# A change to a kernel

A Trainium2 kernel in raw Bass. Each change is traced through the code before it is run; then its result is given, and at the end why.

## The inputs

From the reference program:

~~~python
D_MODEL = 1024
BATCH = 1
SEQ = 512
DEPTH = 1
S5_GROUP = 16
S5_WIDTH = D_MODEL // 2
S5_GROUPS = S5_WIDTH // S5_GROUP
S5_STATE = 64
S5_DT_MIN = 0.001
S5_DT_MAX = 0.1
GLA_HEADS = 4
GLA_VAL_WIDTH = D_MODEL // 2
GLA_DV = GLA_VAL_WIDTH // GLA_HEADS
GLA_DK = GLA_DV // 2
GLA_KEY_WIDTH = GLA_HEADS * GLA_DK
GLA_GATE_RANK = 16
GLA_TAU = 16.0
GLA_CHUNK = 64
D_FF = ((8 * D_MODEL // 3 + 255) // 256) * 256
EPS = 1e-6
IN_SIZES = (S5_WIDTH, GLA_KEY_WIDTH, GLA_KEY_WIDTH, GLA_VAL_WIDTH, GLA_VAL_WIDTH,
            GLA_GATE_RANK, D_MODEL, D_MODEL)
IN_COLS = sum(IN_SIZES)
_first_inputs = first_inputs
_narrow_inputs = first_inputs
LRU_WIDTH = D_MODEL * 5 // 4
LRU_HEADS = 10
LRU_HEAD_DIM = LRU_WIDTH // LRU_HEADS
LRU_C = 8.0
LRU_CONV = 4
POOL_WIDTH = D_MODEL
POOL_WINDOWS = (2, 4, 8, 16)
POOL_GROUPS = len(POOL_WINDOWS)
POOL_GROUP_DIM = POOL_WIDTH // POOL_GROUPS
N_BRANCHES = 2
IN_WIDTH = LRU_WIDTH + POOL_WIDTH + N_BRANCHES * D_MODEL
FFN_CONV = 3
def setup_inputs(seed=0):
    out = dict(first_inputs(seed))
    for name, value in second_inputs(seed + 1).items():
        if name != "x":
            out[name + "_2"] = value
    return out
def setup_inputs(seed=0):
    import zlib
    import numpy as np
    out = dict(_drawn_inputs(seed))
    spreads = {}
    factors = {'s5_glu_b': 3.228,
     'g_mix_2': 8.0,
     'w_in_2': 8.0,
     'b_gate_2': 64.0,
     'conv_a_w_2': 64.0,
     'conv_a_b_2': 64.0,
     'wa_f_2': 64.0,
     'ba_f_2': 64.0,
     'wx_f_2': 64.0,
     'bx_f_2': 64.0,
     'lam_f_2': 64.0,
     'wa_b_2': 64.0,
     'ba_b_2': 64.0,
     'wx_b_2': 64.0,
     'bx_b_2': 64.0,
     'lam_b_2': 64.0,
     'w_pool_2': 8.0,
     'b_pool_2': 64.0,
     'pool_scale_2': 8.0,
     'p_a_2': 64.0,
     'p_b_2': 8.0,
     'w_out_2': 8.0,
     'g_ffn_2': 8.0,
     'w_up_2': 8.0,
     'conv_f_w_2': 8.0,
     'conv_f_b_2': 64.0,
     'w_down_2': 8.0}
    for name, (base, spread) in spreads.items():
        noise = np.random.default_rng([zlib.crc32(name.encode()), seed]).standard_normal(out[name].shape)
        drawn = base * np.exp(spread * noise) if base else spread * noise
        out[name] = __import__('jax').numpy.asarray(drawn.astype(out[name].dtype))
    for name, factor in factors.items():
        out[name] = (out[name] * factor).astype(out[name].dtype)
    return out
~~~

## The kernel

This version passes the check below. Parts that the changes do not touch are left out, as marked.

~~~python
import numpy as np
import concourse.bass as bass
from concourse import mybir
from contextlib import ExitStack
F32 = mybir.dt.float32
F32R = mybir.dt.float32r
U32 = mybir.dt.uint32
ALU = mybir.AluOpType
ACT = mybir.ActivationFunctionType
P = 128
S = 512
D = 1024
# ... lines 13 to 33 left out
DV, DK, CHUNK = 128, 64, 64
NCH = S // CHUNK
PAIRS = S // P
# ... lines 37 to 47 left out
EDGE = max(WINDOWS) // 2
# ... lines 49 to 57 left out
    at = head_step(h)
    return M2["wp"][0] + 1 + at // KD, at % KD
def unit_begins(i):
    at = KD * (i - M2["wp"][0] - 1)
# ... lines 62 to 66 left out
        self.sem, self.base, self.local, self.turn, self.per = sem, 0, 0, None, 0
# ... lines 68 to 75 left out
    before = [t.base + t.local for t in tallies]
# ... lines 77 to 79 left out
        t.per = t.base - b
# ... lines 81 to 88 left out
    before = [t.base + t.local for t in tallies]
# ... lines 90 to 92 left out
        t.per = t.base - b
# ... lines 94 to 101 left out
    at, out = 0, {}
# ... lines 103 to 115 left out
def build(nc, A, out):
    ctx = ExitStack()
    with ctx:
        def sem(name):
            return ctx.enter_context(nc.semaphore(name))
# ... lines 121 to 134 left out
        ut = put("ut", [P, 2, S])
# ... lines 136 to 140 left out
        causal = put("causal", [P, P])
# ... lines 142 to 198 left out
        ek = put("ek", [P, 2, S], at=at_kb(0))
        q_heads = put("q_heads", [P, 2, 2, S], at=at_kb(4))
        q_f, eq = q_heads[:, 0, :, :], q_heads[:, 1, :, :]
        k_f = put("k_f", [P, 2, S], at=at_kb(12))
        v_t = put("v_t", [P, PAIRS, 4 * DV], at=at_kb(16))
        r_f = put("r_f", [P, 4, S], at=at_kb(24))
        st = put("st", [P, 2, NCH + 1, DV], at=at_kb(32))
        decay = put("decay", [P, 2, NCH], at=at_kb(100))
        kend_t = put("kend_t", [P, PAIRS, 2, P], at=at_kb(102))
        s_t = put("s_t", [P, 2, 4, P], at=at_kb(106))
# ... lines 209 to 237 left out
        bank = [ctx.enter_context(nc.psum_tensor(f"bank{i}", [P, S], F32)) for i in range(4)]
        xb_all = ctx.enter_context(nc.psum_tensor("xb", [P, 4, S], F32))
        DB = [bank[0:2], bank[2:4]]
        XB = [xb_all[:, i, :] for i in range(4)]
# ... lines 242 to 321 left out
        masked = sem("masked")
        dstate_out = sem("dstate_out")
        state_in = sem("state_in")
        o_out = sem("o_out")
        o_kept = sem("o_kept")
# ... lines 327 to 362 left out
        def pool_banks(nb):
            return XB[0:2], XB[2:4], DB[(nb + M2["wp"][0]) % 2], XB[0:2]
# ... lines 365 to 369 left out
        def _(sp):
# ... lines 371 to 388 left out
            def trig_to_dram():
                sp.wait_ge(trig_ready, 4)
                for m in range(4):
                    at = 2 * STEP5 * P
                    js = slice(4 * m, 4 * m + 4)
# ... lines 394 to 437 left out
            def mixer1(nb):
# ... lines 439 to 442 left out
                def table(m):
                    sp.dma_start(tab[m][:, :], tab_kept[m]).then_inc(tab_in[m], 16)
                    for i in range(4):
                        rows = slice(F5 * i, F5 * (i + 1))
                        sp.dma_start(kw5[m][rows, :, rows],
                                     taps_kept[rows, m, :].rearrange("p (d f) -> p d f", f=F5)).then_inc(tab_in[m], 16)
# ... lines 449 to 487 left out
            def first_loads(src):
                for q in range(4):
                    cols = slice(q * S, (q + 1) * S)
# ... lines 491 to 505 left out
            for t in range(2):
                tok = slice(t * S // 2, (t + 1) * S // 2)
                for k, n in STORES[t]:
                    sp.wait_ge(out_ready, KD * t + k + n)
                    sp.dma_start(out[k * P:(k + n) * P, tok].rearrange("(m p) s -> p m s", p=P), x[:, k:k + n, tok])\
# ... lines 511 to 513 left out
        def _(pool):
            steps = Tally(pool_step)
            def then(ins):
                ins.then_inc(pool_step, 1)
                pool.wait_ge(pool_step, steps.step())
# ... lines 519 to 538 left out
            then(pool.memset(causal[:, :], 1.0))
            then(pool.affine_select(out=causal[:, :], in_=causal[:, :], compare_op=ALU.is_ge, fill=0.0, base=0,
                                    pattern=[[1, P]], channel_multiplier=-1))
            pool.memset(causal[0:CHUNK, CHUNK:P], 0.0)
# ... lines 543 to 552 left out
        def _(act):
            def high(nb, it, width):
# ... lines 555 to 558 left out
                act.activation(whi[s][:, 0:width], raw[s][:, 0:width], ACT.Copy).then_inc(w_hi, 1)
# ... lines 560 to 564 left out
            def then(ins):
                ins.then_inc(act_step, 1)
                act.wait_ge(act_step, steps.step())
# ... lines 568 to 577 left out
            def turn_sines(g):
                act.wait_ge(turned, g + 1)
                act.wait_ge(trig_ready, g)
                act.activation(turn_s[:, :], ut[:, 0, :], ACT.Sin, scale=float(np.pi))
                then(act.activation(turn_c[:, :], ut[:, 0, :], ACT.Abs))
                act.activation(turn_c[:, :], turn_c[:, :], ACT.Sin, scale=-float(np.pi), bias=half_pi)
                act.activation(turn_q[:, :], turn_s[:, :], ACT.Square, scale=float(np.sqrt(2.0))).then_inc(sines, 1)
            def row_dt():
                act.wait_ge(row_in, 16)
                act.activation(lam_row[:, 2, :], lam_row[:, 2, :], ACT.Exp).then_inc(row_exp, 1)
            def row_angles():
                act.wait_ge(row_ready, 2)
                act.activation(lam_row[:, 0, :], lam_row[:, 0, :], ACT.Exp)
                act.activation(row_c[:, :], ut[:, 1, :], ACT.Sin, scale=0.5)
                then(act.activation(row_d[:, :], ut[:, 1, :], ACT.Abs))
                act.activation(row_d[:, :], row_d[:, :], ACT.Sin, scale=-0.5, bias=half_pi).then_inc(row_sines, 1)
            def keep_taps():
                act.wait_ge(taps_done, 1)
                act.activation(taps[:, :, :], XB[2], ACT.Copy).then_inc(taps_kept_in, 1)
            def mixer1(nb):
                widths = 16 * [UNIT] + 10 * [4 * 2 * P] + 4 * [UNIT]
                def bank_of(i, m):
                    return DB[(nb + i) % 2][m][:, :]
                def log_gate():
                    for m in range(2):
                        act.wait_ge(z_neg, m + 1)
                        b = VECS["gla_a_up_b"] + m
                        last = act.activation(lt[:, m, :], XB[m][:, :], ACT.Abs, bias=vec[:, b:b + 1])
                    then(last)
                    then(act.activation(lt[:, :, :], lt[:, :, :], ACT.Exp, scale=-1.0))
                    act.activation(lt[:, :, :], lt[:, :, :], ACT.Ln, bias=ones[:, 0:1]).then_inc(ln_out, 1)
                def decays():
                    act.wait_ge(bcum, 2)
                    act.wait_ge(spilled, 16 * KD)
                    act.activation(eq[:, :, :], la[:, :, :], ACT.Exp, scale=1.0 / 16)
                    act.activation(ek[:, :, :], la[:, :, :], ACT.Exp, scale=-1.0 / 16).then_inc(exps_out, 1)
                def decay_rest():
                    act.wait_ge(rest_ready, 1)
                    act.activation(lt[:, :, :], lt[:, :, :], ACT.Exp, scale=1.0 / 16).then_inc(rest_exp, 1)
                def keep_kend():
                    act.wait_ge(kend_out, 1)
                    for half in range(2):
                        act.activation(kend_t[:, 2 * half:2 * half + 2, :, :], XB[half][:, :], ACT.Copy)\
                            .then_inc(kend_in, 1)
                def keep_o(p):
# ... lines 623 to 630 stand in the diff
                def sigmoids(u):
                    act.wait_ge(gates_in, u + 1)
                    g, n = (gate_s, u) if u < 4 else (gate_g, u - 4)
                    act.activation(g[:, 2 * n:2 * n + 2, :], g[:, 2 * n:2 * n + 2, :], ACT.Sigmoid)\
                        .then_inc(gate_ready, 1)
                def gelu_z(m):
                    act.wait_ge(y5_out, m + 1)
                    act.activation(z_f[:, m, :].rearrange("p (c s) -> p s c", s=STEP5),
                                   XB[2].rearrange("p (s c) -> p s c", s=STEP5), ACT.Gelu_apprx_tanh)\
                        .then_inc(z_act, 1)
                def high_z(m):
                    act.wait_ge(o_out, PAIRS)
                    act.wait_ge(yg_ready, PAIRS)
                    act.wait_ge(z_act, m + 1)
                    act.activation(z_hi[:, m, :], z_f[:, m, :], ACT.Copy).then_inc(z_high, 1)
                def high_mix(u):
                    for m in range(2 * u, 2 * u + 2):
                        act.wait_ge(mix_sum, m + 1)
                        act.activation(mix_hi_1[:, m, :], gate_s[:, m, :], ACT.Copy).then_inc(mix_high, 1)
                def glu(u):
                    i = M1["glu"] + u
                    act.wait_ge(pe_done, nb + i + 1)
                    for m in range(2):
                        if u:
                            act.wait_ge(glu_used, m + 1)
                        b = VECS["s5_glu_b"] + 2 * u + m
                        a = act.activation(ut[:, m, :], bank_of(i, m), ACT.Sigmoid, bias=vec[:, b:b + 1])
                        a.then_inc(glu_act, 1)
                jobs = {1: [guess_roots], 2: [log_gate], 4: [decays], 7: [decay_rest],
                        M1["r"] + 2: [lambda: silu_r(0)], M1["r"] + 3: [lambda: silu_r(1)]}
                for u in range(8):
                    jobs.setdefault(M1["gs"] + u + 2, []).append(lambda u=u: sigmoids(u))
                jobs[PAIR_FIRST + 1].insert(0, keep_kend)
                for p in range(PAIRS):
                    at = jobs[PAIR_FIRST + 1 + p]
                    at.insert(len(at) - 1, lambda p=p: keep_o(p))
                    at.insert(len(at) - 1, guess_roots)
                for m, i in enumerate(DRIVE5):
                    jobs.setdefault(i + 2, []).insert(0, lambda m=m: gelu_z(m))
                for m in range(4):
                    jobs.setdefault(M1["pgla"] + m, []).append(lambda m=m: high_z(m))
                for u in range(2):
                    jobs.setdefault(M1["glu"] + u + 1, []).append(lambda u=u: glu(u))
                for u in range(4):
                    jobs.setdefault(M1["ps5"] + u + 2, []).append(lambda u=u: high_mix(u))
# ... lines 676 to 679 left out
            def mixer2(nb):
# ... lines 681 to 688 left out
                def lru_functions(h):
# ... lines 690 to 695 left out
                    for n, (name, dst) in enumerate((("ba", ut), ("bx", lru_i[:, q, :, :]))):
                        for d in range(2):
                            c = VECS[name + "_" + "fb"[d] + "_2"] + h
                            last = act.activation(dst[:, d, :], XB[2 * d + n][:, :], ACT.Tanh, scale=0.5,
# ... lines 700 to 704 left out
                    for n, func, dst, ready in ((1, ACT.Exp, lru_a, lru_exp), (0, ACT.Tanh, lru_v, lru_th)):
                        for d in range(2):
                            c = d * HEADS + h
                            last = act.activation(dst[:, q, d, :], ut[:, d, :], func, scale=lam[:, n, c:c + 1],
# ... lines 709 to 805 left out
            def final_gains():
                def gain(m, tok):
                    c = VECS["g_final_2"] + m
                    act.activation(x[:, m, tok], x[:, m, tok], ACT.Identity, scale=vec[:, c:c + 1]).then_inc(gained, 1)
                halves = [slice(t * S // 2, (t + 1) * S // 2) for t in range(2)]
                act.wait_ge(acc_ready, ACC_BEFORE_LAST + 1)
                for m in range(KD - 2):
                    gain(m, slice(0, S))
# ... lines 814 to 820 left out
            def first_high():
                act.dma_start(vec[:, 0:KD], A["vec"][:, 0:KD]).then_inc(vec_first, 16)
                act.wait_ge(vec_first, 16)
                act.activation(first_gain[:, :], vec[:, VECS["ffn1_norm"]:VECS["ffn1_norm"] + KD], ACT.Copy)\
                    .then_inc(gain_kept, 1)
                act.wait_ge(gain_kept, 1)
                for k in range(KD):
# ... lines 828 to 830 left out
                    if k % 2 == 0:
                        q = k // 2
                        cols = slice(q * S, (q + 1) * S)
                        act.wait_ge(piece_in[q], 16)
                        act.activation(whi[0][:, cols], raw[0][:, cols], ACT.Copy)\
                            .then_inc(piece_hi if q < 3 else w_hi, 1)
            def first_square(k0, k1):
                for k in range(k0, k1):
                    act.activation(first_squares[:, k, :], x[:, k, :], ACT.Square).then_inc(first_sq, 1)
# ... lines 840 to 848 left out
        def _(pe):
# ... lines 850 to 854 left out
            def first_unit():
                w = whi[0], wlo[0]
                for k in range(KD):
# ... lines 858 to 861 left out
                    cols = [slice((2 * k + m) * P, (2 * k + m + 1) * P) for m in range(2)]
# ... lines 863 to 897 left out
            def unit(nb, it, K, M, hi, lo, ready=None, between={}):
# ... lines 899 to 902 left out
                for k in range(K):
# ... lines 904 to 907 left out
                    for m in range(M):
                        at = (k * M + m) * P
                        last = product(DB[s][m][:, :], (whi[s], wlo[s]), slice(at, at + P),
# ... lines 911 to 914 left out
            def sum_squares(accs=(acc,)):
                pe.wait_ge(acc_ready, nacc.step())
                for n, a in enumerate(accs):
                    for c in range(4):
                        last = pe.matmul(XB[0][F5 * c:F5 * (c + 1), n * P:(n + 1) * P], ones[:, 0:F5],
# ... lines 920 to 922 left out
            def spread_roots(width=P, columns=False, at=0):
                pe.wait_ge(roots_made, n_made.step())
                for c in range(4):
                    row = slice(F5 * c, F5 * c + 1)
                    last = pe.matmul(xb_all[:, c, at:at + width], ones[row, :], roots[row, 0:width], start=True, stop=True)
                if columns:
                    last = pe.matmul(XB[0][:, 2 * P:2 * P + 4], roots[:, 0:P], ident[:, ::F5], start=True, stop=True)
# ... lines 930 to 936 left out
            def build_taps():
                pe.wait_ge(read_ready, STEP5 + 1)
                for j in range(T5):
                    m, rows = j // 4, slice(F5 * (j % 4), F5 * (j % 4 + 1))
                    for part in range(2):
                        last = pe.matmul(XB[2][rows, m * P:(m + 1) * P], b_in[:, part, j, :],
                                         read_all[:, 0:STEP5, part, j, :], start=part == 0, stop=part == 1)
                last.then_inc(taps_done, 1)
            def last_pair(nb, tiles):
                for t in range(2):
                    tok = slice(t * S // 2, (t + 1) * S // 2)
                    for j in range(2):
# ... lines 949 to 952 left out
                        for k in range(tiles):
# ... lines 954 to 959 left out
                            last = product(DB[s][t][:, 0:S // 2], (whi[s], wlo[s]), slice(k * P, (k + 1) * P),
                                           hhi[:, k, tok], hlo[:, k, tok], k == 0, k == tiles - 1)
                        last.then_inc(tail_out, 1)
                half_sums(1, sq, last_sq, n_sq)
                for _ in range(IDLE):
                    pe.matmul(XB[0][:, P:2 * P], ident[:, :], ident[:, :], start=True, stop=True)
                half_spread(1)
            n_sq = Tally(last_sq)
            def half_sums(t, src, ready, tally):
                pe.wait_ge(ready, tally.step())
                for c in range(2 * t, 2 * t + 2):
                    at = c if src is acc else 4 + c
                    last = pe.matmul(XB[2 * t][:, at:at + 1], src[:, c * P:(c + 1) * P], ones[:, 0:1],
                                     start=True, stop=True)
                last.then_inc(sums_out, 1)
            def half_spread(t):
                pe.wait_ge(rs_ready, n_root.step())
                for c in range(2 * t, 2 * t + 2):
                    last = pe.matmul(XB[2 * t + 1][:, c * P:(c + 1) * P],
                                     nstat[:, c:c + 1].broadcast_to([P, P]), ident[:, :], start=True, stop=True)
# ... lines 980 to 1009 left out
                        rolled(pe, KD // 2 - 1, down_turn, [])
                        last_pair(nb + KD - 2, tiles)
                    else:
                        rolled(pe, KD // 2, down_turn, [])
                    nb += KD
                    hs[0] += tiles
                us[0] += KD
            def mixer1(nb):
                def a_up():
                    pe.wait_ge(aup_in, 16)
                    pe.wait_ge(alow_ready, 1)
                    for m in range(2):
                        last = pe.matmul(XB[m][:, :], aup[:, m * P:(m + 1) * P], alow[:, :], start=True, stop=True)
                    last.then_inc(aup_out, 1)
                def a_low():
                    pe.wait_ge(low_ready, 1)
                    pe.wait_ge(roots_used, 1)
                    for r in range(2):
                        for j in range(4):
                            at = 4 * r + j
                            last = pe.matmul(XB[3][F5 * j:F5 * (j + 1), :], low_w[:, at * F5:(at + 1) * F5],
                                             x[:, at, :], start=r == 0, stop=r == 1)
                    last.then_inc(alow_out, 1)
                def v_unit(i, side):
                    s = (nb + i) % 2
                    pe.wait_ge(w_lo, nb + i + 1)
                    pe.wait_ge(evac[s], (nb + i) // 2)
                    for t in range(PAIRS):
                        dst = DB[s][t // 2][:, (t % 2) * 2 * P:(t % 2 + 1) * 2 * P]
                        tok = slice(t * P, (t + 1) * P)
                        for k in range(KD):
                            if (t * KD + k) % 4 == 0:
                                for job in side.get((t * KD + k) // 4, ()):
                                    job()
                            cols = slice(k * 2 * P, (k + 1) * 2 * P)
                            pe.matmul(dst, uhi[:, k, tok], whi[s][:, cols], start=k == 0, stop=False)
                            pe.matmul(dst, uhi[:, k, tok], wlo[s][:, cols], start=False, stop=False)
                            last = pe.matmul(dst, ulo[:, k, tok], whi[s][:, cols], start=False, stop=k == KD - 1)
                    last.then_inc(pe_done, 1)
                def turn_kend():
                    pe.wait_ge(gla_in, 1)
                    for p in range(PAIRS):
                        for g in range(2):
                            at = ((p % 2) * 2 + g) * P
                            last = pe.transpose(XB[p // 2][:, at:at + P], k_f[:, g, p * P:(p + 1) * P], ident[:, :])
# ... lines 1055 to 1073 stand in the diff
                    pe.wait_ge(kend_in, 2)
                    for c in range(2):
                        rows_t = slice(c * CHUNK, (c + 1) * CHUNK)
                        for h in range(4):
                            g, rows = head(h)
                            last = pe.matmul(XB[c][rows, g * P:(g + 1) * P],
# ... lines 1080 to 1100 stand in the diff
                    for h in range(4):
                        last = pe.matmul(XB[0][F5 * h:F5 * (h + 1), 2 * P:3 * P], ones[:, 0:F5],
                                         ut[:, 1, h * P:(h + 1) * P], start=True, stop=True)
                    last.then_inc(sums_out, 1)
                def o_spread(p):
                    spread_roots(at=2 * P)
                def drive(m):
                    pe.wait_ge(tab_in[m], 80)
                    s = (nb + M1["s5"] + m // 2) % 2
                    pe.wait_ge(evac[s], (nb + M1["s5"] + m // 2) // 2 + 1)
                    if m == 0:
                        pe.wait_ge(z_neg, 2)
                        pe.wait_ge(ln_out, 1)
                    else:
                        pe.wait_ge(bu_read, m)
                        pe.wait_ge(z_act, m)
                    for part in range(2):
                        for s in range(STEP5):
                            at = (2 * s + part) * P
                            for i in range(4):
                                rows = slice(F5 * i, F5 * (i + 1))
                                last = pe.matmul(XB[i][:, part * C5:(part + 1) * C5], tab[m][rows, at:at + P],
                                                 s5in[m][rows, s, :], start=s == 0, stop=s == STEP5 - 1)
                    last.then_inc(bu_out, 1)
                def read_out(m):
                    pe.wait_ge(kw_ready, m + 1)
                    pe.wait_ge(bu_read, m + 1)
                    for d in range(STEP5):
                        pe.matmul(XB[2][:, d * C5:S], kw5[m][:, d, :], s5in[m][:, 0:STEP5 - d, :],
                                  start=d == 0, stop=False)
                    pe.wait_ge(state_ready, m + 1)
                    for k in range(STEP5):
                        for part in range(2):
                            for i in range(4):
                                rows = slice(F5 * i, F5 * (i + 1))
                                at = 2 * STEP5 * P + 2 * S + (2 * k + part) * P + F5 * i
                                last = pe.matmul(XB[2][rows, k * C5:(k + 1) * C5], tab[m][:, at:at + F5],
                                                 state5[m % 2][:, part, i, :], start=False,
                                                 stop=k == STEP5 - 1 and part == 1)
                    last.then_inc(y5_out, 1)
                gla_slots = (4, scores), (5, state_steps), (7, outputs), (8, o_sums), (11, o_spread)
                between = {i: {} for i in range(M1_UNITS)}
                between[0][5] = [sum_squares]
                between[0][7] = [lambda: spread_roots(columns=True)]
                between[1] = {0: [a_low], 4: [a_up]}
# ... lines 1146 to 1168 left out
            for _ in range(STILL):
                pe.matmul(XB[0][:, 0:P], zeros[:, :], zeros[:, :], start=True, stop=True)
            pe.wait_ge(const_made, 1)
            def mixer2(nb):
                def head_gates(h):
# ... lines 1174 to 1180 left out
                    for n in range(4):
                        last = pe.matmul(XB[n][:, :], wg[q][:, n, :], xa[:, h, :],
                                         start=True, stop=True)
                    last.then_inc(lru_out, 1)
                def pool_unit(i):
# ... lines 1186 to 1188 left out
                    for g in range(4):
                        if g == 3:
                            pe.wait_ge(wp_read, 1)
                        for k in range(2):
                            pe.wait_ge(pooled, 2 * g + k + 1)
                            for m in range(2):
                                at = ((2 * g + k) * 2 + m) * P
                                last = product(pool_banks(nb)[g][m][:, :], (whi[s], wlo[s]), slice(at, at + P),
# ... lines 1197 to 1226 left out
        def _(dve):
            steps = Tally(dve_step)
            def then(ins):
                ins.then_inc(dve_step, 1)
                dve.wait_ge(dve_step, steps.step())
# ... lines 1232 to 1254 left out
            def root_mean(at=0, over=D):
                dve.wait_ge(sums_out, n_norm.step())
                dve.tensor_scalar(mean[:, 0:P], XB[0][:, at:at + P], 1.0 / over, EPS, ALU.mult, ALU.add)\
# ... lines 1258 to 1272 left out
            def keep_inverse(inv):
                then(dve.tensor_copy(by_chunk(inv[:, :]), xb_all[:, :, 0:P]))
            def norm_x(gain, ready):
                for k in range(KD):
                    xk = by_chunk(x[:, k, :])
                    dve.scalar_tensor_tensor(out=xk, in0=xk, scalar=col(gain, k), in1=xb_all[:, :, P:2 * P],
# ... lines 1279 to 1297 left out
            def turn(g):
                js = slice(4 * g, 4 * g + 4)
                steps_b = steps4[:, :].unsqueeze(1).broadcast_to([P, 4, C5])
                hi, lo = (v5[:, n, js].unsqueeze(2).broadcast_to([P, 4, C5]) for n in (12, 13))
                a, b = (ut[:, n, :].rearrange("p (j c) -> p j c", j=4) for n in range(2))
# ... lines 1303 to 1308 left out
            def trig(g):
                dve.wait_ge(sines, g + 1)
                js = slice(4 * g, 4 * g + 4)
# ... lines 1312 to 1317 left out
            def row_steps():
                tt, ts, stt = dve.tensor_tensor, dve.tensor_scalar, dve.scalar_tensor_tensor
                n, th = ut[:, 0, :], ut[:, 1, :]
# ... lines 1321 to 1328 left out
            def row_factors():
                tt, ts, stt = dve.tensor_tensor, dve.tensor_scalar, dve.scalar_tensor_tensor
                dve.wait_ge(row_sines, 1)
                then(tt(out=ut[:, 0, :], in0=row_c[:, :], in1=row_c[:, :], op=ALU.mult))
                stt(out=ut[:, 1, :], in0=row_c[:, :], scalar=2.0, in1=row_d[:, :], op0=ALU.mult, op1=ALU.mult)
                then(ts(ut[:, 0, :], ut[:, 0, :], -2.0, 1.0, ALU.mult, ALU.add))
                tt(out=lam_row[:, 1, :], in0=ut[:, 0, :], in1=lam_row[:, 0, :], op=ALU.mult)
                then(tt(out=lam_row[:, 2, :], in0=ut[:, 1, :], in1=lam_row[:, 0, :], op=ALU.mult))
            def drive_power(s):
# ... lines 1338 to 1342 left out
                tt(out=ut[:, 0, :], in0=im, in1=ai, op=ALU.mult)
                tt(out=drive_all[:, s, 1, :], in0=re, in1=ai, op=ALU.mult)
                then(tt(out=ut[:, 1, :], in0=im, in1=ar, op=ALU.mult))
                then(tt(out=drive_all[:, s, 0, :], in0=drive_all[:, s, 0, :], in1=ut[:, 0, :], op=ALU.subtract))
                tt(out=drive_all[:, s, 1, :], in0=drive_all[:, s, 1, :], in1=ut[:, 1, :], op=ALU.add)\
                    .then_inc(drive_ready, 1)
                dve.wait_ge(drive_ready, STEP5 - 1 - s)
            def read_power(k):
                tt = dve.tensor_tensor
                def v(n):
                    return v5[:, n, :].unsqueeze(2).broadcast_to([P, T5, F5])
                t0, t1 = (ut[:, n, :].rearrange("p (j f) -> p j f", j=T5) for n in range(2))
# ... lines 1355 to 1439 left out
            def last_pair(nb):
                tt, ts, stt = dve.tensor_tensor, dve.tensor_scalar, dve.scalar_tensor_tensor
                def add_in(t, j):
                    m, tok = KD - 2 + j, slice(t * S // 2, (t + 1) * S // 2)
                    dve.wait_ge(tail_out, 2 * t + j + 1)
                    then(tt(out=x[:, m, tok], in0=DB[(nb + j) % 2][t][:, 0:S // 2], in1=x[:, m, tok], op=ALU.add))
                    square = tt(out=sq[:, tok], in0=x[:, m, tok], in1=x[:, m, tok], op=ALU.mult)
                    if j:
                        square.then_inc(last_sq, 1)
                    else:
                        then(square)
                        tt(out=acc[:, tok], in0=acc[:, tok], in1=sq[:, tok], op=ALU.add).then_inc(acc_ready, 1)
                def part_means(t):
                    dve.wait_ge(sums_out, n_norm.step())
                    ts(nstat[:, 4 + 2 * t:6 + 2 * t], XB[2 * t][:, 2 * t:2 * t + 2], 1.0 / D, EPS, ALU.mult, ALU.add)
                def half_root(t):
                    dve.wait_ge(sums_out, n_norm.step())
                    stt(out=nstat[:, 2 * t:2 * t + 2], in0=XB[2 * t][:, 4 + 2 * t:6 + 2 * t], scalar=1.0 / D,
                        in1=nstat[:, 4 + 2 * t:6 + 2 * t], op0=ALU.mult, op1=ALU.add).then_inc(rt_ready, 1)
                def scaled(t, m0, m1):
                    tok = slice(t * S // 2, (t + 1) * S // 2)
                    xs = x[:, m0:m1, tok]
                    root = XB[2 * t + 1][:, tok].unsqueeze(1).broadcast_to([P, m1 - m0, S // 2])
# ... lines 1463 to 1482 left out
            def gained_low():
                dve.wait_ge(low_in, 16)
                gain = vec[:, VECS["mix_norm"]:VECS["mix_norm"] + KD].unsqueeze(2).broadcast_to([P, KD, F5])
# ... lines 1486 to 1586 left out
            def mixer2(nb):
# ... lines 1588 to 1600 left out
                def conv_in(u):
                    i = M2["ua"][u]
                    done(i)
                    for m in range(2):
                        ins = tt(out=ut[:, m, :], in0=bank_of(i, m), in1=inv_late[:, :], op=ALU.mult)
                    freed(i, ins)
                    for m in range(2):
                        n = 2 * u + m
                        src, dst = ut[:, m, :], xa[:, n, :]
# ... lines 1610 to 1617 left out
                def windows(g):
# ... lines 1619 to 1623 left out
                    for m, src in enumerate((win[0], win_odd)):
# ... lines 1625 to 1633 left out
                        sums, tok = now[:, EDGE:EDGE + S], src[:, EDGE:EDGE + S]
                        then(stt(out=mean, in0=sums, scalar=1.0 / WINDOWS[g], in1=tok, op0=ALU.mult,
                                 op1=ALU.subtract))
                        for side, at in ((0, 0), (1, S - EDGE)):
# ... lines 1638 to 1640 left out
                            then(tt(out=part, in0=part, in1=tok[:, at:at + EDGE], op=ALU.subtract))
# ... lines 1642 to 1676 left out
                def lru_variance(h):
# ... lines 1678 to 1685 left out
                    then(stt(out=i, in0=i, scalar=1.0, in1=xa[:, h:h + 1, :].broadcast_to([P, 2, S]),
                             op0=ALU.add, op1=ALU.mult))
                def lru_scans(h):
# ... lines 1689 to 1693 left out
                    for d, way in ((0, slice(None)), (1, slice(None, None, -1))):
# ... lines 1695 to 1721 left out
                def two_roots():
                    dve.engine_nop().then_inc(acc_ready, 1)
                    dve.wait_ge(sums_out, n_norm.step())
                    then(ts(mean[:, P:2 * P], XB[0][:, 0:P], 1.0 / D, EPS, ALU.mult, ALU.add))
                    then(ts(mean[:, 0:P], mean[:, P:2 * P], EPS, None, ALU.mult))
                    stt(out=mean[:, 0:P], in0=XB[0][:, P:2 * P], scalar=1.0 / D, in1=mean[:, 0:P],
# ... lines 1728 to 1766 left out
            def mixer1(nb):
# ... lines 1768 to 1782 left out
                                   op0=ALU.mult, op1=ALU.mult) if scale else \
                            tt(out=dst[:, m, :], in0=bank_of(i, m), in1=inv_first[:, :], op=ALU.mult)
                    freed(i, last)
                def state_inputs(u):
                    i = M1["s5"] + u
                    done(i)
                    for m in range(2):
                        last = tt(out=s5in[2 * u + m][:, :, :].rearrange("p s c -> p c s"),
                                  in0=bank_of(i, m).rearrange("p (c s) -> p c s", s=STEP5),
                                  in1=inv_first[:, :].rearrange("p (c s) -> p c s", s=STEP5), op=ALU.mult)
                    freed(i, last)
                def direct(m):
                    dve.wait_ge(tab_in[m], 80)
                    stt(out=kw5[m][:, 0, :], in0=ident[:, :], scalar=col("s5_d", m), in1=kw5[m][:, 0, :],
                        op0=ALU.mult, op1=ALU.add).then_inc(kw_ready, 1)
                def values(u):
                    i = M1["v"] + u
                    done(i)
                    if u == 0:
                        dve.wait_ge(y5_out, 1)
                    for t in range(PAIRS):
                        last = ts(v_t[:, t, u * 2 * P:(u + 1) * 2 * P],
                                  bank_of(i, t // 2)[:, (t % 2) * 2 * P:(t % 2 + 1) * 2 * P],
                                  nstat[:, t:t + 1], None, ALU.mult)
                    freed(i, last)
                def gate_r(u):
                    i = M1["r"] + u
                    done(i)
                    tt(out=r_f[:, 2 * u, :], in0=bank_of(i, 0), in1=inv_first[:, :], op=ALU.mult)
                    freed(i, tt(out=r_f[:, 2 * u + 1, :], in0=bank_of(i, 1), in1=inv_first[:, :], op=ALU.mult))
                    dve.engine_nop().then_inc(r_in, 1)
                def gates(u):
                    i = M1["gs"] + u
                    g, n = (gate_s, u) if u < 4 else (gate_g, u - 4)
                    done(i)
                    dve.wait_ge(y5_out, 4)
                    tt(out=g[:, 2 * n, :], in0=bank_of(i, 0), in1=inv_first[:, :], op=ALU.mult)
                    freed(i, tt(out=g[:, 2 * n + 1, :], in0=bank_of(i, 1), in1=inv_first[:, :], op=ALU.mult))
                    dve.engine_nop().then_inc(gates_in, 1)
                def gated_r(u):
                    dve.wait_ge(r_ready, u + 1)
                    for m in (2 * u, 2 * u + 1):
                        last = ts(r_f[:, m, :], r_f[:, m, :], col("gla_out_norm", m), None, ALU.mult)
                    then(last)
# ... lines 1827 to 1834 stand in the diff
                    for c in range(2):
                        n = 2 * p + c
                        for g in range(2):
                            last = stt(out=st[:, g, n + 1, :], in0=st[:, g, n, :], scalar=decay[:, g, n:n + 1],
                                       in1=XB[c][:, g * P:(g + 1) * P],
                                       op0=ALU.mult, op1=ALU.add)
                        if c == 0:
                            then(last)
                    last.then_inc(state_in, 1)
                    dve.wait_ge(state_in, p + 1)
                def pair_out(p):
                    dve.wait_ge(spread, n_spread.step())
                    tok = slice(p * P, (p + 1) * P)
                    tt(out=by_chunk(sq[:, :]), in0=by_chunk(ut[:, 0, :]), in1=xb_all[:, :, 2 * P:3 * P],
                       op=ALU.mult).then_inc(roots_used, 1)
                    dve.wait_ge(roots_used, 2 + p)
                    y = sq[:, :].rearrange("p (h q) -> p h q", h=4)
                    then(tt(out=y, in0=y, in1=r_f[:, :, tok], op=ALU.mult))
                    then(dve.tensor_copy(yg_hi[:, :, tok], y))
                    tt(out=yg_lo[:, :, tok], in0=y, in1=yg_hi[:, :, tok].bitcast(F32), op=ALU.subtract)\
                        .then_inc(yg_ready, 1)
                    dve.wait_ge(yg_ready, p + 1)
                def state_tiles(m):
                    at = 2 * STEP5 * P
                    cos = tab[m][:, at:at + S].rearrange("p (i c) -> p i c", i=4)
                    sin = tab[m][:, at + S:at + 2 * S].rearrange("p (i c) -> p i c", i=4)
                    re, im = xb_all[:, :, 0:C5], xb_all[:, :, C5:2 * C5]
                    wr, wi = rot5[:, 0, :, :], rot5[:, 1, :, :]
                    t = [r.rearrange("p (i c) -> p i c", i=4) for r in (sq[:, :], acc[:, :], ut[:, 0, :], ut[:, 1, :])]
                    dve.wait_ge(tab_in[m], 80)
                    dve.wait_ge(bu_out, m + 1)
                    tt(out=wr, in0=re, in1=cos, op=ALU.mult)
                    tt(out=t[0], in0=im, in1=sin, op=ALU.mult)
                    tt(out=wi, in0=im, in1=cos, op=ALU.mult)
                    tt(out=t[1], in0=re, in1=sin, op=ALU.mult).then_inc(bu_read, 1)
                    dve.wait_ge(bu_read, m + 1)
                    tt(out=wr, in0=wr, in1=t[0], op=ALU.add)
                    then(tt(out=wi, in0=wi, in1=t[1], op=ALU.subtract))
                    for i in range(4):
                        mag = v5[:, 0, 4 * m + i:4 * m + i + 1].broadcast_to([P, C5])
                        for part in range(2):
                            w = rot5[:, part, i, :]
                            last = dve.tensor_tensor_scan(w, mag, w, 0.0, ALU.mult, ALU.add)
                    then(last)
                    if m >= 2:
# ... lines 1880 to 1900 left out
                def glu(u):
                    i = M1["glu"] + u
                    for m in range(2):
                        n = 2 * u + m
                        dve.wait_ge(glu_act, n + 1)
                        tt(out=sq[:, :], in0=z_f[:, n, :], in1=ut[:, m, :], op=ALU.mult).then_inc(glu_used, 1)
# ... lines 1907 to 1934 left out
                        ins = tt(out=x[:, m + n, :], in0=bank_of(i, n), in1=x[:, m + n, :], op=ALU.add)
                    freed(i, ins)
                    for n in range(2):
                        square_in(m + n)
                        prepare(gain_of("ffn2_norm"), m + n)
                root()
                keep_inverse(inv_first)
                dve.tensor_copy(nstat[:, 0:4], XB[0][:, 2 * P:2 * P + 4]).then_inc(roots_used, 1)
                dve.wait_ge(alow_out, 1)
                dve.wait_ge(read_out, 16 * 4)
                dve.wait_ge(taps_out, 16)
                tt(out=alow[:, :], in0=XB[3], in1=inv_first[:, :], op=ALU.mult).then_inc(alow_ready, 1)
                dve.memset(state5[0][:, :, :, 0:1], 0.0)
                dve.memset(state5[1][:, :, :, 0:1], 0.0)
                state_inputs(0)
                dve.wait_ge(aup_out, 1)
                for m in range(2):
                    ts(la[:, m, :], XB[m], col("gla_a_up_b", m), 0.0, ALU.add, ALU.min).then_inc(z_neg, 1)
                then(dve.memset(first_of_chunk[:, :], 1.0))
                then(dve.memset(first_of_chunk[:, ::CHUNK], 0.0))
                direct(0)
                state_inputs(1)
                dve.wait_ge(ln_out, 1)
                then(tt(out=la[:, :, :], in0=la[:, :, :], in1=lt[:, :, :], op=ALU.subtract))
                for m in range(2):
                    dve.tensor_tensor_scan(la[:, m, :], first_of_chunk[:, :], la[:, m, :], 0.0, ALU.mult, ALU.add)\
                       .then_inc(bcum, 1)
                state_tiles(0)
                copy_out(M1["k"], k_f)
                direct(1)
                copy_out(M1["q"], q_f, DK ** -0.5)
                state_tiles(1)
                values(0)
                direct(2)
                dve.wait_ge(exps_out, 1)
                la4 = la[:, :, :].rearrange("p m (n c) -> p m n c", c=CHUNK)
                for m in range(2):
                    last = tt(out=lt[:, m, :].rearrange("p (n c) -> p n c", c=CHUNK),
                              in0=la4[:, m, :, CHUNK - 1:CHUNK].broadcast_to([P, NCH, CHUNK]),
                              in1=la4[:, m, :, :], op=ALU.subtract)
                last.then_inc(rest_ready, 1)
                dve.tensor_copy(decay[:, :, :], eq[:, :, CHUNK - 1::CHUNK])
                then(tt(out=ek[:, :, :], in0=k_f[:, :, :], in1=ek[:, :, :], op=ALU.mult))
                values(1)
                state_tiles(2)
# ... lines 1980 to 1988 stand in the diff
                tt(out=k_f[:, :, :], in0=k_f[:, :, :], in1=lt[:, :, :], op=ALU.mult).then_inc(gla_in, 1)
                gates(0)
                then(dve.memset(st[:, :, 0, :], 0.0))
                gated_r(0)
                gated_r(1)
                for p in range(PAIRS):
                    if p:
                        pair_out(p - 1)
                    mask(p)
                    states(p)
                    gates(p + 1)
                    root_mean(2 * P, DV)
                    newton()
                gates(5)
                pair_out(PAIRS - 1)
                gates(6)
                gates(7)
                for u in range(4):
                    z_low(u)
                    attention_branch(u)
                glu(0)
                glu(1)
                for u in range(4):
                    merge(u)
                then(dve.memset(acc[:, :], 0.0))
                dve.wait_ge(x_back, 16 * KD)
                for u in range(4):
                    residual(M1["wout"] + u, 2 * u)
            dve.memset(zeros[:, :], 0.0).then_inc(still, 1)
            then(dve.memset(acc[:, :], 0.0))
            dve.wait_ge(vec_first, 16)
            for k in range(KD):
                dve.wait_ge(first_hi, k + 1)
                dve.scalar_tensor_tensor(out=ulo[:, k, :], in0=x[:, k, :], scalar=vec[:, VECS["ffn1_norm"] + k:
                                                                                      VECS["ffn1_norm"] + k + 1],
                                         in1=uhi[:, k, :].bitcast(F32), op0=ALU.mult, op1=ALU.subtract)\
                    .then_inc(u_ready, 1)
                if k % 2 == 0:
                    q = k // 2
                    cols = slice(q * S, (q + 1) * S)
                    dve.wait_ge(*((piece_hi, q + 1) if q < 3 else (w_hi, 1)))
                    dve.tensor_tensor(out=wlo[0][:, cols], in0=raw[0][:, cols], in1=whi[0][:, cols].bitcast(F32),
                                      op=ALU.subtract).then_inc(piece_lo if q < 3 else w_lo, 1)
            for k in range(KD):
# ... lines 2033 to 2071 left out
def state_rows_of(w):
    t = w.reshape(4, 4, P, F5) if w.ndim == 3 else np.broadcast_to(w.reshape(4, 4, P, 1), (4, 4, P, F5))
# ... lines 2074 to 2101 left out
    at = np.cumsum([0, 512, 256, 256, 512, 512, 16, D, D])
# ... lines 2103 to 2139 left out
~~~

## The check

Each version is built for the chip and then run in the instruction-level simulator with its race detector on. The run must end, and the outputs must be finite and agree with the reference within bounds. A version can fail by a data race, a semaphore race, a deadlock, NaN or inf, wrong values, a read of memory that it has not written, or a refusal by the build. The simulator fills memory that was never written with NaN and refuses most reads of bytes that still belong to an earlier tile.

## Change 1, to the kernel above

~~~diff
--- before.py
+++ after.py
@@ -623,8 +623,10 @@
                     act.wait_ge(o_out, p + 1)
                     if p:
                         act.wait_ge(yg_ready, p)
-                    act.activation(ut[:, 0, :], XB[3][:, :], ACT.Copy)
-                    act.activation(ut[:, 1, :], XB[3][:, :], ACT.Square).then_inc(o_kept, 1)
+                    o = xb_all[:, 2:4, 0:2 * P].rearrange("p odd (g q) -> p odd g q", g=2)
+                    kept, squared = (ut[:, i, :].rearrange("p (g odd q) -> p odd g q", g=2, odd=2) for i in range(2))
+                    act.activation(kept, o, ACT.Copy)
+                    act.activation(squared, o, ACT.Square).then_inc(o_kept, 1)
                 def silu_r(u):
                     act.wait_ge(r_in, u + 1)
                     act.activation(r_f[:, 2 * u:2 * u + 2, :], r_f[:, 2 * u:2 * u + 2, :], ACT.Silu).then_inc(r_ready, 1)
@@ -1055,19 +1057,17 @@
                     last.then_inc(kend_out, 1)
                 def head(h):
                     return h // 2, slice(DK * (h % 2), DK * (h % 2) + DK)
-                def q_of(h):
-                    return eq if h % 2 else q_f
                 def scores(p):
                     pe.wait_ge(gla_in, 1)
                     if p:
-                        pe.wait_ge(masked, p)
+                        pe.wait_ge(o_kept, p)
                         pe.wait_ge(roots_used, 1 + p)
                     else:
                         pe.wait_ge(z_act, 4)
                     tok = slice(p * P, (p + 1) * P)
                     for h in range(4):
                         g, rows = head(h)
-                        last = pe.matmul(XB[2][:, h * P:(h + 1) * P], ek[:, g, tok], q_of(h)[:, g, tok],
+                        last = pe.matmul(XB[2 + h % 2][:, g * P:(g + 1) * P], ek[rows, g, tok], eq[rows, g, tok],
                                          start=True, stop=True)
                     last.then_inc(scores_out, 1)
                 def state_steps(p):
@@ -1080,21 +1080,28 @@
                                              kend_t[rows_t, p, g, rows], v_t[rows_t, p, h * DV:(h + 1) * DV],
                                              start=True, stop=True)
                     last.then_inc(dstate_out, 1)
+                def o_cell(h, c):
+                    at = h // 2 * P + c * CHUNK
+                    return XB[2 + h % 2][:, at:at + CHUNK]
                 def outputs(p):
                     pe.wait_ge(masked, p + 1)
                     pe.wait_ge(state_in, p + 1)
                     if p:
                         pe.wait_ge(o_kept, p)
-                    o = XB[3].rearrange("p (h q) -> p h q", h=4)
-                    for h in range(4):
-                        pe.matmul(o[:, h, :], v_t[:, p, h * DV:(h + 1) * DV], s_t[:, p % 2, h, :],
-                                  start=h == 0, stop=False)
+                    for g in range(2):
+                        for c0 in range(2):
+                            for odd in range(2):
+                                h, c = 2 * g + odd, (c0 + odd) % 2
+                                keys = slice(c * CHUNK, (c + 1) * CHUNK)
+                                pe.matmul(o_cell(h, c), v_t[keys, p, h * DV:(h + 1) * DV],
+                                          s_t[keys, p % 2, h, keys], start=g == c0 == 0, stop=False)
                     for g in range(2):
                         for c in range(2):
                             tok = slice(p * P + c * CHUNK, p * P + (c + 1) * CHUNK)
-                            last = pe.matmul(o[:, 2 * g:2 * g + 2, c * CHUNK:(c + 1) * CHUNK],
-                                             st[:, g, 2 * p + c, :], q_heads[:, :, g, tok],
-                                             start=False, stop=g == c == 1)
+                            for h in (2 * g, 2 * g + 1):
+                                rows = head(h)[1]
+                                last = pe.matmul(o_cell(h, c), st[rows, g, 2 * p + c, :], eq[rows, g, tok],
+                                                 start=False, stop=g == c == 1)
                     last.then_inc(o_out, 1)
                 def o_sums(p):
                     pe.wait_ge(o_kept, p + 1)
@@ -1827,8 +1834,9 @@
                 def mask(p):
                     dve.wait_ge(scores_out, p + 1)
                     then(dve.memset(s_t[:, p % 2, :, :], 0.0))
-                    dve.copy_predicated(s_t[:, p % 2, :, :], causal[:, :].bitcast(U32).unsqueeze(1)
-                                        .broadcast_to([P, 4, P]), XB[2][:, :].rearrange("p (h q) -> p h q", h=4))\
+                    dve.copy_predicated(s_t[:, p % 2, :, :].rearrange("p (g odd) q -> p odd g q", odd=2),
+                                        causal[:, :].bitcast(U32).unsqueeze(1).unsqueeze(1).broadcast_to([P, 2, 2, P]),
+                                        xb_all[:, 2:4, 0:2 * P].rearrange("p odd (g q) -> p odd g q", g=2))\
                        .then_inc(masked, 1)
                 def states(p):
                     dve.wait_ge(dstate_out, p + 1)
@@ -1980,9 +1988,6 @@
                 gate_r(0)
                 direct(3)
                 then(tt(out=eq[:, :, :], in0=q_f[:, :, :], in1=eq[:, :, :], op=ALU.mult))
-                dve.memset(q_f[DK:P, :, :], 0.0)
-                then(dve.tensor_copy(q_f[0:DK, :, :], eq[0:DK, :, :]))
-                dve.memset(eq[0:DK, :, :], 0.0)
                 gate_r(1)
                 state_tiles(3)
                 dve.wait_ge(rest_exp, 1)
~~~

### Trace

1. Hunks in order.
- `keep_o`: ACT now reads `xb_all[:, 2:4, 0:2 * P]` (XB[2] and XB[3], columns 0..255) and writes both halves of `ut`.
- `q_of` is removed. `scores` waits on `o_kept` p in place of `masked` p, contracts 64 rows, and writes XB[2 + h % 2].
- `outputs`: `o_cell` puts even heads in XB[2] and odd heads in XB[3]. It issues 8 value products of K=64, then 8 state products of K=64.
- `mask`: reads both banks through a p, odd, g, q view.
- The zero-padding of `q_f` and `eq` is removed, with one `then`.

2. Layout of `keep_o`. Head h = 2g + odd. `o_cell(h, c)` is bank 2+odd, columns g*128 + c*64. The source view is odd with bank stride 512, g with stride 128, q. The destination `(g odd q)` puts head h at column 128h + q. Head 3, c=1: XB[3] columns 192..255 go to `ut` columns 448..511. `o_sums` reads `ut[:, 1, h * P:(h + 1) * P]` and `pair_out` reads `(h q)`, so both agree. Each operand has partitions plus three free dimensions, and ScalarE may read PSUM. The ISA's 4-D layout covers it.

3. `scores` values. Earlier, even heads used `q_f` with rows 64..127 zero, and odd heads used `eq` with rows 0..63 zero. Both zero halves only removed the other head. Now `ek[rows]` and `eq[rows]` start at the same partition, 0 or 64, and take the same 64 products. Does `eq` hold the scaled q in both halves? `then(tt(out=eq..., in0=q_f..., in1=eq...))` writes all 128 rows and is waited for before `gla_in` is raised. The removed memsets are the only code that cleared half of `eq`. Each remaining use takes `rows`, so nothing needs the zeros.

4. `scores` waits. For p=0, XB[3] is a new target. Its last reader is `state_tiles(3)`, which raises `bu_read` to 4. PE's `read_out(3)` waits for that, and `z_act` 4 lies behind its `y5_out`. XB[2]'s last reader is `gelu_z(3)`, closed by `z_act` 4. For p=1, `o_kept` 1 means ACT's second read of both banks has finished, and the first precedes it on ACT's strict FIFO. Is the lost `masked` p needed? `o_kept` p follows `o_out` p, which follows `outputs(p-1)` and its `pe.wait_ge(masked, p)`. That chain carries it. `roots_used` 2 covers `pair_out(0)` reading columns 256..383. For p=3 the values are 3 and 4, the same chain.

5. `mask`. Destination `(g odd)` gives stride 256 for g and 128 for odd, and the source is bank odd, column 128g. Head 1 reads XB[3] columns 0..127, which `scores` wrote for h=1. The two unsqueezes make the mask [P,2,2,P]. Only one tensor input is in the PSUM family besides the SBUF mask, and the dtype is 4 bytes. Three free dimensions for a predicated copy seem to fit the 3-D patterns of the engine; the Trainium skill does not state this opcode's limit.

6. Is it right to skip the off-diagonal 64-blocks? `causal` keeps query >= key, so keys 64..127 against queries 0..63 are zero. `pool.memset(causal[0:CHUNK, CHUNK:P], 0.0)` clears the other block. `s_t` is zero there, so `s_t[keys, ..., keys]` holds everything.

7. Accumulation flags. `start=g == c0 == 0` is true for two products only: h=0,c=0 in XB[2] and h=1,c=1 in XB[3]. Each clears its bank's written-bits across all four quadrants (M=128). The other three cells of each bank then overwrite on first touch, and the state products add. Could a second start wipe a partial sum? Each bank gets exactly one, and it comes first there. As the Trainium skill's PSUM page states, only bits are cleared, so columns 256..383 keep their data. Those were consumed anyway (`roots_used`). `stop=g == c == 1` is reached once per head parity, so both banks are stopped.

8. The cells overlap the scores: XB[2] and XB[3] columns 0..255 hold scores, then outputs. `pe.wait_ge(masked, p + 1)` orders DVE's read first. `states(p)` reads XB[0] and XB[1] only. ACT reads after `o_out`, and PE's next XB[2]/XB[3] writes, `spread_roots`, follow `o_sums`, which waits on `o_kept` p+1.

9. State products. `st[rows, g, 2p+c, :]` and `eq[rows, g, tok]` both start at partition 0 or 64. The old form with zero-padded q gave the same sums. p=3, c=1 reads slot 7, written by `states(2)`, and `state_in` 4 covers it.

10. Row tiles. K=64 products at partitions 0 and 64 may run concurrently, and the Trainium skill warns that different row tiles must not write one bank at the same time. In `scores`, row tile 0 goes to XB[2] and row tile 1 to XB[3]. The value products run (bank,row tile): (2,0), (3,1), (2,1), (3,0), (2,0), (3,1), (2,1), (3,0). The state products alternate (2,0), (3,1). So bank 2 does receive both row tiles without a semaphore. Neighbours: (2,0)/(3,1) differ in bank; (3,1)/(2,1) and (3,0)/(2,0) share a row tile, so the second must stream after the first. At the join, (3,0) then (2,0) share rows, and the later (3,1) starts after that. No adjacent pair has one bank with two row tiles.

11. Does that order them strictly? The skill says matmuls start and complete in program order, and PSUM writes land in issue order. Product 3 on row tile 1 waits for product 2 to leave those rows, and product 1 was issued before product 2. Streams into one bank therefore should not overlap. The page still asks software for synchronisation, so a detector demanding a semaphore between row tiles of one bank would object. The printed lines do not show one that strict.

12. Completion. `o_out` is on the last product; in-order completion makes one increment enough, across row tiles too.

13. Weighing. Values, layouts, waits and written-bits close. The riskiest access is the third value product, row tile 1 into XB[2] after row tile 0 wrote there, closed by the `(c0 + odd) % 2` interleave plus in-order matmuls. The forecast is a pass, with a bank conflict on PE as the main alternative.

Verdict before the run: it passes the check (chance of passing: 70 in 100).

### Result

The version failed with a data race.

~~~text
PsumBankConflict: PSUM bank conflict (core 0): PE WRITE(xb) and the earlier PE WRITE(xb) both use PSUM bank 6, partitions 0-31, and nothing orders them: the earlier instruction is PE instruction #2564 and engine PE is only synchronized with PE instructions through #2551. PSUM collision: two Tensor Engine matmuls from different row tiles (stationary operands at SBUF partitions 0 and 64, tiling mode 64x128) write the same PSUM bank quadrant (partitions 0-127 and 0-127) without ordering. The PE array runs different row tiles of one tiling mode concurrently; on trn2 this is NRT error 1004 (PSUM_COLLISION) at 4 or more fp32 columns per matmul and silently wrong sums at 1-2 columns.
Prior Instruction I-4106 :  PE Matmult wait:S[state_in]>=1 out=[dt.float32@xb_set+1024:[[2048, 128], [1, 64]]] in=[dt.float32@s_t_132_set:[[1024, 64], [1, 64]], dt.float32@v_t_127_set:[[2048, 64], [1, 128]]] start_tensor_calc=True stop_tensor_calc=False tile_size=(64, 128) tile_position=(0, 0) 
Current Instruction I-4108 :  PE Matmult out=[dt.float32@xb_set+1088:[[2048, 128], [1, 64]]] in=[dt.float32@s_t_132_set+65600:[[1024, 64], [1, 64]], dt.float32@v_t_127_set+131072:[[2048, 64], [1, 128]]] start_tensor_calc=False stop_tensor_calc=False tile_size=(64, 128) tile_position=(64, 0) 
~~~

## Trying a fix

The message names `outputs(0)`: the wait is `state_in` >= 1. I-4106 is the product of h=0, c=0, from partition 0 into `xb_set+1024`, which is XB[2] column 0. I-4108 is h=0, c=1 (g=0, c0=1, odd=0), from partition 64 into +1088, column 64 of that bank. The product of h=1, c=1 between them goes to XB[3] and gives no order. Slicing both operands with `keys` set this off; steps 10 and 11 saw the pair but took issue order for enough. XB[3] has the same slip, for both g. Swapping loops cannot cure it: each bank needs both key halves. A repair must contract all 128 keys in one product per head, without row tiles. `scores` and the state products keep one row tile per bank.

~~~diff
--- before.py
+++ after.py
@@ -1089,11 +1089,8 @@
                     if p:
                         pe.wait_ge(o_kept, p)
-                    for g in range(2):
-                        for c0 in range(2):
-                            for odd in range(2):
-                                h, c = 2 * g + odd, (c0 + odd) % 2
-                                keys = slice(c * CHUNK, (c + 1) * CHUNK)
-                                pe.matmul(o_cell(h, c), v_t[keys, p, h * DV:(h + 1) * DV],
-                                          s_t[keys, p % 2, h, keys], start=g == c0 == 0, stop=False)
+                    for h in range(4):
+                        g = h // 2
+                        pe.matmul(XB[2 + h % 2][:, g * P:(g + 1) * P], v_t[:, p, h * DV:(h + 1) * DV],
+                                  s_t[:, p % 2, h, :], start=g == 0, stop=False)
                     for g in range(2):
                         for c in range(2):
~~~

Four 128-row value products replace eight 64-row ones. The masked blocks of `s_t` are zero, so the sums stay the same. Heads 0 and 1 start XB[2] and XB[3] once each; heads 2 and 3 find clear bits and overwrite. State products then add with row tile 0 in XB[2] and row tile 64 in XB[3] only. The remaining risk is the change from full rows to row tile 64 inside XB[3]; the message limits its rule to one tiling mode. A later fault could also be hidden. Chance of passing: 85 in 100.

The patched version passed the check.

The run confirms that full-row value products clear the conflict; the patched version was not run on a chip. It cures the fault: no bank now takes both row tiles in `outputs`. Given up is the 64-key split of the value products, while both banks and the 64-row scores and state products stay. "A repair must contract all 128 keys" is too strong: a PE wait that covers the earlier product before a bank changes row tile could also serve. One bank per key half alone would not, because the state products of even and odd heads would then add into each bank from both row tiles.

## Why change 1 failed

The PSUM page decides the case: row tiles of one tiling mode may run at once, and software has to order their writes to one bank quadrant. Before the change, `scores` and `outputs` used all 128 rows, so no row tiles existed there. A chip is exposed too: the PSUM page records an error at this width. Whether this exact interleave overlaps on silicon was not run.

The trace in hindsight. Steps 10 and 11 went wrong. Step 10 listed "(2,0), (3,1), (2,1), (3,0)", which contains the failing pair, then closed it with "No adjacent pair has one bank with two row tiles". The rule concerns unordered products, not neighbours, and a product between two others orders nothing.

Step 11 inferred order from "matmuls start and complete in program order" and a shared row tile. The PSUM page asks for software synchronisation between different row tiles all the same. The step noted that a detector might object, then set the point aside because the printed lines did not show one.

The joins were dismissed in the same way. The value product h2 c1 (rows 64, XB[2]) precedes the state product h0 c0 (rows 0, XB[2]), a further instance that the message does not reach. The patched version lacks it, because its value products use all 128 rows. Step 13 rested on the same closure.

Step 9 also misnamed a writer, without bearing on the failure: `states(p)` writes slots 2p+1 and 2p+2, so slot 7 comes from `states(3)`, not `states(2)`. The wait for `state_in` 4 does cover it.

To carry over. When a K=128 matmul is split into K=64 products on partitions 0 and 64, list every PSUM bank with the row tiles that write it. Two row tiles of one tiling mode that write one bank quadrant are a fault unless a wait or an explicit drain on PE lets the earlier write complete before PE issues the later one; other products issued between them do not replace that wait or drain.
